# A change to a kernel

A Trainium2 kernel in raw Bass. Each change is traced through the code before it is run; then its result is given, and at the end why.

## The inputs

From the reference program:

~~~python
D_MODEL = 1024
BATCH = 1
SEQ = 1024
DEPTH = 1
CHUNK = 64
CONV_CH = D_MODEL // 2
CONV_WIDTH = 31
RET_HEADS = 8
RET_DV = (D_MODEL // 2) // RET_HEADS
RET_DK = RET_DV // 2
D_MIX = CONV_CH + RET_HEADS * RET_DV
N_MEM = 256
XATTN_HEADS = 4
XATTN_HEAD_DIM = D_MODEL // XATTN_HEADS
D_FF = 4 * D_MODEL
ROPE_BASE = 10000.0
EPS = 1e-6
IN_SPLITS = (CONV_CH, CONV_CH, RET_HEADS * RET_DK, RET_HEADS * RET_DK, RET_HEADS * RET_DV, RET_HEADS * RET_DV)
D_IN = sum(IN_SPLITS)
GRID_W = 64
CTX_LEN = 256
N_HEADS = 8
N_KV_HEADS = 2
HEAD_DIM = 64
GQA_GROUP = N_HEADS // N_KV_HEADS
ATT_WIDTH = N_HEADS * HEAD_DIM
KV_WIDTH = N_KV_HEADS * HEAD_DIM
CONV_WIDTH_2 = D_MODEL - ATT_WIDTH
CONV_GROUPS = 8
CONV_K = 3
WINDOW = 128
BLOCK = 128
ROPE_THETA = 10000.0
N_EXPERTS = 16
EC_CAPACITY_FACTOR = 2
D_EXPERT = 1024
IN_WIDTH = ATT_WIDTH + 2 * KV_WIDTH + 3 * CONV_WIDTH_2
_drawn_inputs = setup_inputs
def setup_inputs(seed=0):
    out = dict(first_inputs(seed))
    for name, value in second_inputs(seed + 1).items():
        if name != "x":
            out[name + "_2"] = value
    return out
def setup_inputs(seed=0):
    import zlib
    import numpy as np
    out = dict(_drawn_inputs(seed))
    spreads = {}
    factors = {'norm_mix_w': 2.868,
     'conv_b': 3.204,
     'conv_ln_w': 5.297,
     'conv_ln_b': 6.616,
     'ret_gn_w': 6.232,
     'norm_xattn_w': 8.0,
     'norm_mem_w': 8.0,
     'norm_mlp_w': 3.073,
     'ctx_2': 3.867,
     'b_ada_2': 4.615,
     'sink_2': 8.0,
     'g_ffn_2': 3.066}
    for name, (base, spread) in spreads.items():
        noise = np.random.default_rng([zlib.crc32(name.encode()), seed]).standard_normal(out[name].shape)
        drawn = base * np.exp(spread * noise) if base else spread * noise
        out[name] = __import__('jax').numpy.asarray(drawn.astype(out[name].dtype))
    for name, factor in factors.items():
        out[name] = (out[name] * factor).astype(out[name].dtype)
    return out
~~~

## The kernel

This version passes the check below. Parts that the changes do not touch are left out, as marked.

~~~python
from contextlib import ExitStack
import numpy as np
import concourse.bass as bass
from concourse import mybir
from concourse.alu_op_type import AluOpType as ALU
ACT = mybir.ActivationFunctionType
F32 = mybir.dt.float32
F32R = mybir.dt.float32r
BF16 = mybir.dt.bfloat16
I32 = mybir.dt.int32
U32 = mybir.dt.uint32
AX = mybir.AxisListType.X
P = 128
S = 1024
# ... lines 15 to 75 left out
def build(nc, x, mem, positions, norm_mix_w, w_in, conv_w, conv_b, conv_ln_w, conv_ln_b, ret_gn_w, w_out,
# ... lines 77 to 85 left out
    O_RAW, O_WH, O_WL = BASE, BASE + 16 * K, BASE + 32 * K
# ... lines 87 to 94 left out
    WL = at("w_lo", [P, 8, 512], F32R, O_WL)
# ... lines 96 to 107 left out
    CS = at("silu_c", [P, 2, 8], F32, o); o += 64
# ... lines 109 to 252 left out
    BK = [PAIR[i // 2][:, 512 * (i % 2):512 * (i % 2 + 1)] for i in range(8)]
    with ExitStack() as stack:
        def sem(name):
            return stack.enter_context(nc.semaphore(name))
        w_raw = [sem("w_raw0"), sem("w_raw1")]
        w_hi, w_ready, w_used = sem("w_hi_made"), sem("w_ready"), sem("w_used")
# ... lines 259 to 278 left out
        T_C = [plan(1, "a" if part == "b" else "d") for _, part, _ in CONV_ORDER][0]
# ... lines 280 to 284 left out
        for _ in range(NFB):
# ... lines 286 to 337 left out
        def split_hi(b, off=0, width=512, js=range(4)):
            for j in js:
# ... lines 340 to 346 left out
                nc.scalar.activation(WH[:, 2 * j:2 * j + 2, 0:width], raw[:, half, 2 * (j % 2):2 * (j % 2) + 2, 0:width],
                                     ACT.Copy).then_inc(w_hi, 1)
        def split_lo(b, off=0, width=512, js=range(4)):
            for j in js:
                nc.vector.wait_ge(w_hi, off * 4 + 4 * b + j + 1)
                nc.vector.tensor_tensor(WL[:, 2 * j:2 * j + 2, 0:width],
# ... lines 353 to 366 left out
        def gemm_tokens(b, n0, lo=0, hi=NT, before=None, after=None, lhs=None, rhs_cols=(0, 512), lhs_k=None, ends=True):
            for t in range(lo, hi):
# ... lines 369 to 376 left out
                for k in range(8):
                    if t == lo and k % 2 == 0:
                        nc.tensor.wait_ge(w_ready, 4 * b + k // 2 + 1)
                    m = mm3(acc(n)[:, 0:w], hi_of(k) if lhs_k else Lh[:, k, :], lo_of(k) if lhs_k else Ll[:, k, :], WH[:, k, rhs_cols[0]:rhs_cols[1]],
                            WL[:, k, rhs_cols[0]:rhs_cols[1]], k == 0, k == 7)
# ... lines 382 to 386 left out
        def gemm_features(b, n0, before=None, after=None, off=0):
            for m_ in range(8):
# ... lines 389 to 392 left out
                for k in range(8):
                    if m_ == 0 and k % 2 == 0:
                        nc.tensor.wait_ge(w_ready, off * 4 + 4 * b + k // 2 + 1)
                    m = mm3(acc(n0 + m_)[:, :], WH[:, k, c * P:(c + 1) * P], WL[:, k, c * P:(c + 1) * P],
# ... lines 397 to 404 left out
        def gemm_pair(b, n0, col, begins, ends, after=None):
            for m_ in range(4):
                c, h = pair_part(m_)
                wait_acc_free(n0 + m_)
                for k in range(8):
                    if begins and m_ == 0 and k % 2 == 0:
                        nc.tensor.wait_ge(w_ready, 4 * b + k // 2 + 1)
                    m = mm3(acc(n0 + m_)[:, :], WH[:, k, col + c * P:col + (c + 1) * P], WL[:, k, col + c * P:col + (c + 1) * P],
# ... lines 413 to 446 left out
        def norm_hi(i, dst):
            for hb in range(2):
                q = 2 * i + hb
                nc.scalar.wait_ge(nm_tp, q + 1)
                nc.scalar.activation(dst[:, 4 * hb:4 * hb + 4, :], BK[4 + q % 4][:, :].rearrange("p (c n) -> p c n", c=4),
                                     ACT.Copy).then_inc(nm_hi, 1)
# ... lines 453 to 476 left out
            if j >= 1:
                nc.scalar.wait_ge(pl_sd, j)
            nc.scalar.activation(junk[:, :], src, ACT.Square, accum_out=SS[:, 44 + j:45 + j]).then_inc(pl_sq, 1)
            nc.scalar.wait_ge(pl_sq, j + 1)
            nc.scalar.activation(SD[:, 44 + j:45 + j], SS[:, 44 + j:45 + j], ACT.Sqrt, bias=EPSC[:, 0:1],
                                 scale=1.0 / D).then_inc(pl_sd, 1)
        def plain_rows(j, rows):
            nc.vector.wait_ge(pl_sd, j + 1)
            dlink(nc.vector.reciprocal(RS[:, 44 + j:45 + j], SD[:, 44 + j:45 + j]))
            nc.vector.scalar_tensor_tensor(out=rows, in0=rows, scalar=RS[:, 44 + j:45 + j], in1=GF[:, :],
                                           op0=ALU.mult, op1=ALU.mult).then_inc(pl_x, 1)
        def key_blocks(y):
            return 5 if 0 < y // 8 < 7 else 4
        def probs_at(n):
            return PAIR[2][:, n * P:(n + 1) * P] if n < FRONT else PAIR[2][:, 512 + (n - FRONT) * P:512 + (n - FRONT + 1) * P]
        def front_probs(y):
            act, g = nc.scalar, y // 4
            act.wait_ge(at_t, y + 1)
            if g >= 2:
                act.wait_ge(at_o, g - 1)
            act.activation(PT4[:, g % 2, 0:FRONT, y % 4, :], PAIR[2][:, 0:FRONT * P].rearrange("p (n q) -> p n q", n=FRONT),
                           ACT.Copy).then_inc(at_ca, 1)
        def back_probs(y):
            dve, g, n = nc.vector, y // 4, key_blocks(y)
            dve.wait_ge(at_tb, y + 1)
            if g >= 2:
                dve.wait_ge(at_o, g - 1)
            dve.tensor_copy(PT4[:, g % 2, FRONT:n, y % 4, :],
                            PAIR[2][:, 512:512 + (n - FRONT) * P].rearrange("p (n q) -> p n q", n=n - FRONT)).then_inc(at_c, 1)
        def probs_of(x):
            return PB[x % len(PB)]
        def residual_act(b, n0, ni, last=True):
            split_hi(b + 1)
            for t in range(NT):
                if t == 7 and last:
                    split_hi(b + 2)
                if t >= 1:
                    norm_hi(ni + t - 1, a_hi(t - 1))
                nc.scalar.wait_ge(acc_dve, freed(n0 + 8 + t)[1])
                norm_stats(ni + t, X[:, t, :])
            norm_hi(ni + 7, a_hi(7))
        def residual_dve(b, n0, ni, gain_count, loaded=None):
            for half in range(2):
                if half == 1:
                    nc.vector.wait_ge(gain_in, gain_count)
                for t in range(NT):
                    if t == 7:
                        split_lo(b + half + 1)
                    n = n0 + 8 * half + t
                    if loaded:
                        nc.vector.wait_ge(loaded[t], 16)
                    nc.vector.wait_ge(acc_ready, n + 1)
                    xs = X[:, t, 512 * half:512 * (half + 1)]
                    nc.vector.tensor_tensor(xs, xs, acc(n), ALU.add).then_inc(acc_dve, 1)
                    if half == 1:
                        if t >= 1:
                            norm_lo(ni + t - 1, a_hi(t - 1), a_lo(t - 1))
                        norm_rows(ni + t, X[:, t, :])
            norm_lo(ni + 7, a_hi(7), a_lo(7))
        def residual_pe(b, n0, ni):
            gemm_tokens(b, n0)
            gemm_tokens(b + 1, n0 + 8, after=lambda t: norm_transpose(ni + t - 1) if t >= 1 else None)
        N_MIX, N_XAT, N_MEM, N_MLP = 0, 8, 16, 18
        N_B2, N_CTX, N_EXP = 26, 34, 36
        ADA_COLS = 6 * D // 512
        ADA_BOTH = 2
# ... lines 543 to 549 stand in the diff
        conv_n, conv_1 = sem("conv_ops_then_one_hot"), sem("conv_first_taps")
        ret_tp, ret_qx, ret_k, ret_kz = sem("ret_qk_T"), sem("ret_q_decayed"), sem("ret_k_copied"), sem("ret_kz")
        ret_s, ret_st, ret_y, ret_kv, ret_state = (sem(s) for s in ("ret_s", "ret_masked", "ret_y_sum", "ret_kv_sum", "ret_state_new"))
        ret_yg, ret_sq, ret_var, ret_sd, ret_yn, ret_ty, ret_hi, ret_lo = (
            sem(s) for s in ("ret_y_gated", "ret_sq", "ret_var", "ret_sd", "ret_yn", "ret_ty", "ret_hi", "ret_lo"))
        ret_gg, ret_in = sem("ret_gate_gained"), sem("ret_consts_in")
        ln_mean, ln_d, ln_sq, ln_var, ln_sd, ln_rstd, ln_yn, ln_silu, ln_hi, ln_lo = (
            sem("ln_" + s) for s in ("mean", "d", "sq", "var", "sd", "rstd", "yn", "silu", "hi", "lo"))
        x2_in = [sem(f"x_again{t}") for t in range(NT)]
        rows_in = sem("mem_and_ctx_rows_in")
        xa_s, xa_m, xa_e, xa_p, xa_t, xa_pt, xa_o, xa_hi, xa_lo = (
            sem("xa_" + s) for s in ("scores", "max_then_query_lo", "exp_then_query_hi", "probs", "probs_T_then_query_T",
                                     "copied_then_query_copied", "out", "hi", "lo"))
        qs_lo, qs_hi, qs_tp, qs_cp, QS0 = xa_m, xa_e, xa_t, xa_pt, 16
        u_sq, u_hi, u_lo = sem("hidden_squared"), sem("hidden_hi_made"), sem("hidden_lo_made")
        mod_in, gain_made = sem("mod_rows_in"), sem("gain_made")
        wr_in, gt2_in = sem("router_w_in"), sem("gate_row2_in")
        pl_sq, pl_sd, pl_x = sem("final_sum"), sem("final_rms"), sem("final_rows")
        x_saved = sem("x_saved")
        rt_tp, rt_cp, kz_zero = sem("rot_transposed"), sem("rot_copied"), sem("k_zeroed_then_slots")
        u2_pad, c2_n, c2_hi, c2_lo = sem("short_conv_pad_then_token_tiles"), sem("short_conv_ops_then_chosen"), sem("short_conv_hi"), sem("short_conv_lo")
        at_s, at_m, at_e, at_t, at_tb, at_c, at_ca, at_o = (
            sem("wa_" + s) for s in ("scores", "max", "exp", "probs_T_front", "probs_T_back", "copied_dve", "copied_act", "out_T"))
        FRONT = 3
        at_sx, at_es, at_rl, at_rt, at_rb, at_on, at_hi, at_lo = (
            sem("wa_" + s) for s in ("sink_sum", "sink_exp", "inverse", "inverse_T", "inverse_copied", "normed", "hi", "lo"))
        h2_out, x3_out = [sem("h2_out0"), sem("h2_out1")], sem("x3_out")
        x3_new, rt_r, rt_m, rt_e, rt_a, rt_at = (
            sem("router_" + s) for s in ("x", "sum", "max", "exp", "aff", "aff_T"))
        tk, tk_tp, tk_out = sem("smallest_chosen"), sem("smallest_chosen_T"), sem("chosen_out")
        sel_c, sel_r, sel_m, sel_p, oh_made, oh_done = vt_sb, trig, c_silu, kz_zero, conv_n, c2_n
        ew_in, ex_p, ex_hl = x_in[:6], sem("expert_w_pieces_used"), sem("ex_hidden_lo")
        xs_in, y_out = sem("expert_rows_in"), sem("expert_out_stored")
        ex_xl = sem("ex_rows_lo")
        W_SPLIT = 4 * (B_W2 + 2)
        POOL_LO = 3
        ex_xt, ex_xc, ex_sg, ex_he, ex_ht, ex_hc, ex_d, ex_y, ex_gv = (
            sem("ex_" + s) for s in ("rows_T", "rows_copied", "silu", "hidden", "hidden_T", "hidden_copied",
                                     "last_down", "out", "gate_col"))
        ex_u = sem("ex_last_up")
        LASTE = NE - 1
        def first_piece(e):
            return 8 + 12 * (e - 1)
        N15 = first_piece(LASTE)
        fin_out = sem("consts_then_final_out")
        BULK = [x_in[6], x_in[7], x_in[4], x_in[5], x_in[2], x_in[2], x_in[3], x_in[3]]
        BULK_COUNT = [32, 32, 272, 272, 304, 304, 304, 304]
        block = stack.enter_context(nc.Block())
        @block.sync
        def _(sp):
            for t in range(NT):
                sp.dma_start(X[:, t, :], x[0, tok(t), :]).then_inc(x_in[t], 16)
                if t == 0:
                    sp.dma_start(GAIN[:, :], norm_mix_w.partition_broadcast(P)).then_inc(cst_in, 16)
                    sp.dma_start(CST[:, CI:CI + P], consts[:, CI:CI + P]).then_inc(cst_in, 16)
                if t == 3:
                    for half in range(2):
                        src, w = w_source(0, half)
                        sp_load(0, half, src, w)
                    sp.dma_start(CST[:, CO:CPERS], consts[:, CO:CPERS]).then_inc(fin_out, 16)
            def load_blocks(first, last):
                for b in range(first, last):
                    for half in range(2):
                        src, w = w_source(b, half)
                        sp_load(b, half, src, w)
            load_blocks(1, B_WO)
# ... lines 616 to 681 left out
        def _(pool):
# ... lines 683 to 795 left out
            row(SCT[:, :], mod_d[0, 4 * D:5 * D], mod_in)
            pool.wait_ge(at_lo, 8)
            for t in range(NT):
                pool.memset(RSEL[:, t, :, 0], float(P * t)).then_inc(u2_pad, 1)
            row(GAIN[:, :], g_ffn_2[0], mod_in)
            row(SHIFT[:, :], mod_d[0, 3 * D:4 * D], mod_in)
            for t in range(NT):
                pool.dma_start(X[:, t, :], xsave_d[tok(t), :]).then_inc(x2_in[t], 16)
            pool.dma_start(WR[:, :, :], w_router_2[0].rearrange("(k p) n -> p k n", p=P)).then_inc(wr_in, 16)
            for t in range(NT):
                pool.wait_ge(x3_new, t + 1)
                pool.dma_start(acc_d[tok(t), :], X[:, t, :]).then_inc(x3_out, 16)
                pool.wait_ge(nm_xn, N_EXP + t + 1)
                pool.dma_start(h2_d[tok(t), :], XN[:, t % 2, :]).then_inc(h2_out[t % 2], 16)
            row(GT2[:, :], mod_d[0, 5 * D:6 * D], gt2_in)
            pool.wait_ge(x3_out, 16 * NT)
            pool.wait_ge(rt_a, NT)
            aff = AFFALL[:, :, 0:NE]
            pool.tensor_copy(RSEL[:, :, :, 2], aff).then_inc(sel_r, 1)
            pool.wait_ge(sel_r, 3)
            pool.tensor_tensor(GRST[:, :, :], aff, RSEL[:, :, :, 2], ALU.subtract).then_inc(sel_r, 1)
            pool.wait_ge(sel_r, 4)
            pool.tensor_copy(RSEL[:, :, :, 3], GRST[:, :, :]).then_inc(sel_r, 1)
            pool.wait_ge(sel_r, 5)
            pool.tensor_tensor(RSEL[:, :, :, 4], GRST[:, :, :], RSEL[:, :, :, 3], ALU.subtract).then_inc(sel_r, 1)
            for n in range(POOL_LO):
                slot, c = n // 2, slice(2 * (n % 2), 2 * (n % 2) + 2)
                pool.wait_ge(w_hi, W_SPLIT + n + 1)
                pool.tensor_tensor(EWL[slot][:, c, :], EW[slot][:, c, :], EWH[slot][:, c, :], ALU.subtract).then_inc(w_ready, 1)
            for n in range(2):
                pool.wait_ge(h2_out[n], 16 * (NT // 2))
            def gather(e):
                pool.wait_ge(ex_xt, e) if e else None
                pool.indirect_dma_start(XS[:, :], None, h2_d[:, :], bass.IndirectOffsetOnAxis(ap=GI[:, e:e + 1], axis=0)).then_inc(xs_in, 16)
            def scatter(e):
                pool.wait_ge(ex_y, e + 2)
                if e:
                    pool.wait_ge(y_out, 16 * e)
                pool.indirect_dma_start(acc_d[:, :], bass.IndirectOffsetOnAxis(ap=GI[:, e:e + 1], axis=0), YE[:, :], None,
                                        compute_op=ALU.add).then_inc(y_out, 16)
            pool.wait_ge(tk_out, 1)
            gather(0)
            row(GF[:, :], g_final_2, gain_in)
            pool.wait_ge(tk_out, 2)
            for e in range(1, 4):
                gather(e)
            for e in range(NE - 1):
                scatter(e)
                if e + 4 < NE:
                    pool.wait_ge(tk_out, 3 + e // 4)
                    gather(e + 4)
            pool.wait_ge(y_out, 16 * (NE - 1))
            pool.indirect_dma_start(XZ[:, :], None, acc_d[:, :], bass.IndirectOffsetOnAxis(ap=GI[:, NE - 1:NE], axis=0)).then_inc(xs_in, 16)
            pool.wait_ge(fin_out, 16 * NT + 16)
            pool.wait_ge(pl_x, 8 + NT + 1)
            pool.indirect_dma_start(out[0], bass.IndirectOffsetOnAxis(ap=GI[:, NE - 1:NE], axis=0), XZ[:, :], None).then_inc(y_out, 16)
        @block.scalar
        def _(act):
            act.wait_ge(pad_done, 1)
            act.activation(SD[:, 63:64], EPSC[:, 0:1], ACT.Sqrt)
            for t in range(NT):
                act.wait_ge(x_in[t], 16)
                norm_stats(N_MIX + t, X[:, t, :])
                if t >= 1 and t != 4:
                    norm_hi(N_MIX + t - 1, a_hi(t - 1))
                if t == 3:
# ... lines 862 to 870 stand in the diff
                    act.wait_ge(acc_ready, T_C + i + 1)
                    act.activation(YC[:, c, h * 512:(h + 1) * 512], acc(T_C + i)[:, :], ACT.Sigmoid).then_inc(acc_act, 1)
            def first_tap(i):
                c, part, h = CONV_ORDER[i]
                if part == "a":
                    act.wait_ge(acc_dve, freed(T_C + i)[1])
                    act.activation(YC[:, c, h * 512:(h + 1) * 512], U[:, c, h * 512:(h + 1) * 512], ACT.Identity,
                                   scale=VT[:, c, 0:1], bias=VT[:, c, 31:32]).then_inc(conv_1, 1)
            for i in range(7):
                sigmoid_half(i)
                first_tap(i)
            split_hi(1)
            for i in range(7, 14):
                sigmoid_half(i)
                first_tap(i)
                if i == 11:
                    act.wait_ge(trig, 1)
                    act.activation(CS1[:, :, :, :], ANK[:, :, :, :], ACT.Sin).then_inc(trig, 1)
            sigmoid_half(14)
            split_hi(2)
            first_tap(15)
            split_hi(3)
            for t in range(NT):
                if t == 7:
                    split_hi(4)
                act.wait_ge(acc_ready, T_V + t + 1)
                for h in range(HR):
                    c = slice(DV * h, DV * (h + 1))
                    i_ = act.activation(V[:, t, c], acc(T_V + t)[:, c], ACT.Copy, accum_out=VS[:, 0, h:h + 1])
                alink(i_)
                alink(act.activation(VS[:, 1, :], VS[:, 0, :], ACT.Copy, scale=-1.0 / DV))
                for h in range(HR):
                    c = slice(DV * h, DV * (h + 1))
                    i_ = act.activation(V[:, t, c], acc(T_V + t)[:, c], ACT.Identity, bias=VS[:, 1, h:h + 1])
                i_.then_inc(acc_act, 1)
            for t in range(NT):
                act.wait_ge(acc_ready, T_G + t + 1)
                act.activation(G[:, t, :], acc(T_G + t)[:, :], ACT.Silu).then_inc(acc_act, 1)
            def ret_copy(t):
                act.wait_ge(ret_tp, t + 1)
                if t >= 2:
                    act.wait_ge(ret_s, t - 1)
                if t >= 3:
                    act.wait_ge(ret_qx, t - 2)
                act.activation(QKT[:, t % 2, :, :], BK[4][:, :].rearrange("p (g n) -> p g n", g=4), ACT.Copy)
                if t >= 1:
                    act.wait_ge(ret_s, t)
                for j in range(2):
                    i_ = act.activation(QBD[:, :, j, :], BK[4][:, 0:2 * P].rearrange("p (g n) -> p g n", g=2), ACT.Copy,
                                        scale=RGQ[:, 2 + j:3 + j])
                i_.then_inc(ret_k, 1)
            def ret_hi_copy(t):
                act.wait_ge(ret_ty, t + 1)
                act.activation(AH[:, 4:8, tok(t)], BACK[:, :].rearrange("p (c n) -> p c n", c=4), ACT.Copy).then_inc(ret_hi, 1)
            def half(tile, h):
                return tile[:, :, 512 * h:512 * (h + 1)]
            def ln_square(h):
                act.wait_ge(ln_d, h + 1)
                act.activation(half(SQ, h), half(YC, h), ACT.Square).then_inc(ln_sq, 1)
            def ln_sqrt(h):
                act.wait_ge(ln_var, h + 1)
                act.activation(SDL[:, h * 512:(h + 1) * 512], LNB[:, :], ACT.Sqrt, bias=EPSC[:, 0:1]).then_inc(ln_sd, 1)
            def ln_out(h):
                act.wait_ge(ln_yn, h + 1)
                for c in range(4):
                    i_ = act.activation(SQ[:, c, 512 * h:512 * (h + 1)], YC[:, c, 512 * h:512 * (h + 1)], ACT.Silu,
# ... lines 937 to 939 left out
                act.activation(half(CH, h), half(SQ, h), ACT.Copy).then_inc(ln_hi, 1)
# ... lines 941 to 965 left out
            def query_copy(qb, m, n):
                h, c = m // 4, m % 4
                act.wait_ge(acc_ready, n + 1)
                act.activation(QT[:, 4 * qb + c, h * 512:(h + 1) * 512], acc(n), ACT.Copy).then_inc(acc_act, 1)
# ... lines 970 to 975 left out
            for kb in range(2):
                for c in range(4):
# ... lines 978 to 981 left out
                    act.activation(KX[:, 4 * kb + c, :], acc(n)[:, 0:MEM], ACT.Copy).then_inc(acc_act, 1)
            for vb in range(2):
                for m in range(2):
# ... lines 985 to 988 left out
                    act.activation(VX[:, m, 512 * vb:512 * (vb + 1)], acc(n), ACT.Copy).then_inc(acc_act, 1)
# ... lines 990 to 993 left out
            for u in range(16 + 2):
# ... lines 995 to 1002 left out
                if 1 <= u <= 16:
# ... lines 1004 to 1007 left out
                    act.activation(PT[:, w % 2, :, :], BK[6 + w % 2].rearrange("p (c n) -> p c n", c=4), ACT.Copy).then_inc(xa_pt, 1)
                if u >= 2:
# ... lines 1010 to 1012 left out
                    act.activation(AH[:, 4 * hp:4 * hp + 4, tok(t)], BK[w % 4].rearrange("p (c n) -> p c n", c=4),
                                   ACT.Copy).then_inc(xa_hi, 1)
            residual_act(B_XO, T_XO, N_MLP)
            def hidden_hi(m, f):
                h, c = m // 4, m % 4
                act.wait_ge(u_sq, f * 8 + m + 1)
                act.activation(UH[:, c, h * 512:(h + 1) * 512], UF[:, m % 2, :], ACT.Copy).then_inc(u_hi, 1)
# ... lines 1020 to 1029 left out
            def mod_copy(f, i, first=False):
# ... lines 1031 to 1034 left out
                act.activation(MODB[rows, i, :], BK[6 + i][rows, :], ACT.Copy).then_inc(mod_made, 1)
# ... lines 1036 to 1062 left out
            def key_copy(j):
# ... lines 1064 to 1069 left out
                act.activation(KHH[:, :, i_], ps[:, 0:2 * P].rearrange("p (v n) -> p v n", v=2), ACT.Copy)
                act.activation(KLO[0:64, 0, i_], ps[0:64, 2 * P:3 * P], ACT.Copy)
                act.activation(KLO[64:128, 1, i_], ps[64:128, 2 * P:3 * P], ACT.Copy).then_inc(rt_cp, 1)
# ... lines 1073 to 1077 left out
            for m in range(8):
# ... lines 1079 to 1084 left out
                act.activation(U2[:, c, 1 + h * 512:1 + (h + 1) * 512], acc(T_CG + m), ACT.Copy).then_inc(acc_act, 1)
                if m < 2:
                    key_copy(8 + m)
            def query_hi(t):
# ... lines 1089 to 1091 left out
                for kv in range(2):
                    i_ = act.activation(query_parts(t, kv)[0], query_rows(t)[:, 4 * kv:4 * kv + 4, :], ACT.Copy)
                i_.then_inc(qs_hi, 1)
            def query_copy2(t, kv, bank):
                act.wait_ge(qs_tp, QS0 + 2 * t + kv + 1)
                act.activation((AL if kv else AH)[:, 0:4, tok(t)], BK[bank].rearrange("p (c n) -> p c n", c=4),
                               ACT.Copy).then_inc(qs_cp, 1)
            def conv_hi(h):
                act.wait_ge(acc_dve, freed(T_BG + 5 + 2 * h)[1])
                act.activation(AH[:, 4:8, 512 * h:512 * (h + 1)], C2[:, :, 512 * h:512 * (h + 1)], ACT.Copy).then_inc(c2_hi, 1)
# ... lines 1102 to 1113 left out
            for v in range(64 + 16):
# ... lines 1115 to 1137 left out
                if v >= 12 and (v - 12) % 8 == 0 and v < 64 + 12:
# ... lines 1139 to 1142 left out
                    act.activation(RLT[:, :], BK[6 + (t + 1) % 2][:, :], ACT.Copy).then_inc(at_rb, 1)
                if v >= 16 and (v - 16) % 8 == 0 and v < 64 + 16:
                    t = (v - 16) // 8
                    act.wait_ge(at_on, t + 1)
                    act.activation(AH[:, 0:4, tok(t)], OTN[:, :].rearrange("p (c n) -> p c n", c=4), ACT.Copy).then_inc(at_hi, 1)
# ... lines 1148 to 1152 left out
            def h2_copy(t):
                for hb in range(2):
# ... lines 1155 to 1158 left out
                    act.activation(HTR[:, t % 2, 4 * hb:4 * hb + 4, :], BK[4 + q % 2].rearrange("p (c n) -> p c n", c=4),
                                   ACT.Copy).then_inc(nm_hi, 1)
# ... lines 1161 to 1172 left out
            def w_piece_hi(n, slot, j, ring, e):
# ... lines 1174 to 1177 left out
                act.activation(EWH[ring][:, 2 * j:2 * j + 2, :], EW[slot][:, 2 * j:2 * j + 2, :], ACT.Copy).then_inc(w_hi, 1)
            def expert_rows_hi(e):
                act.wait_ge(ex_xt, e + 1)
                act.activation(XTH[:, :, :], PAIR[3][:, :].rearrange("p (c n) -> p c n", c=8), ACT.Copy).then_inc(ex_xc, 1)
            def expert_silu(e, gate_end):
# ... lines 1183 to 1185 left out
                act.activation(SG[:, :], PAIR[0][:, :], ACT.Silu).then_inc(ex_sg, 1)
            def expert_hidden_hi(e):
                act.wait_ge(ex_ht, e + 1)
                act.activation(HTH[:, :, :], PAIR[3][:, :].rearrange("p (c n) -> p c n", c=8), ACT.Copy).then_inc(ex_hc, 1)
            for n in range(2):
                w_piece_hi(n, 0, n, 0, 0)
            for n in range(2):
                act.wait_ge(h2_out[n], 16 * (NT // 2))
            for n in range(2):
                w_piece_hi(2 + n, 1, n, 1, 0)
            act.wait_ge(x3_out, 16 * NT)
            for n in range(2):
                w_piece_hi(4 + n, 2, n, 2, 0)
            expert_rows_hi(0)
            w_piece_hi(6, 3, 0, 0, 0)
            w_piece_hi(7, 3, 1, 0, 0)
            expert_silu(0, 4)
            w_piece_hi(8, 0, 0, 1, 1)
            w_piece_hi(9, 0, 1, 1, 1)
            w_piece_hi(10, 1, 0, 2, 1)
            w_piece_hi(11, 1, 1, 2, 1)
            expert_rows_hi(1)
            w_piece_hi(12, 2, 0, 0, 1)
            w_piece_hi(13, 2, 1, 0, 1)
            def expert_act(e, first=False):
                n = 12 * (e - 1) + 8
                if not first:
                    w_piece_hi(n + 4, 2, 0, 0, e)
                    w_piece_hi(n + 5, 2, 1, 0, e)
                expert_hidden_hi(e - 1)
                w_piece_hi(n + 6, 3, 0, 1, e)
                w_piece_hi(n + 7, 3, 1, 1, e)
                w_piece_hi(n + 8, 4, 0, 2, e - 1)
                w_piece_hi(n + 9, 4, 1, 2, e - 1)
                expert_silu(e, n + 4)
                w_piece_hi(n + 10, 5, 0, 0, e - 1)
                w_piece_hi(n + 11, 5, 1, 0, e - 1)
                w_piece_hi(n + 12, 0, 0, 1, e + 1)
                w_piece_hi(n + 13, 0, 1, 1, e + 1)
                expert_rows_hi(e + 1)
                w_piece_hi(n + 14, 1, 0, 2, e + 1)
                w_piece_hi(n + 15, 1, 1, 2, e + 1)
            expert_act(1, first=True)
            with act.Fori(2, NE - 1) as e:
                expert_act(e)
            w_piece_hi(N15 + 4, 4, 0, 0, LASTE - 1)
            w_piece_hi(N15 + 5, 4, 1, 0, LASTE - 1)
            expert_hidden_hi(LASTE - 1)
            w_piece_hi(N15 + 6, 5, 0, 1, LASTE - 1)
            w_piece_hi(N15 + 7, 5, 1, 1, LASTE - 1)
            w_piece_hi(N15 + 8, 2, 0, 2, LASTE)
            w_piece_hi(N15 + 9, 2, 1, 2, LASTE)
            expert_silu(LASTE, N15 + 4)
            act.activation(SD[:, 63:64], EPSC[:, 0:1], ACT.Sqrt)
            w_piece_hi(N15 + 10, 3, 0, 0, LASTE)
            w_piece_hi(N15 + 11, 3, 1, 0, LASTE)
            w_piece_hi(N15 + 12, 0, 0, 1, NE)
            w_piece_hi(N15 + 13, 0, 1, 1, NE)
            w_piece_hi(N15 + 14, 1, 0, 2, NE)
            w_piece_hi(N15 + 15, 1, 1, 2, NE)
            for half in range(2):
                act.wait_ge(ex_ht, LASTE + half + 1)
                act.activation(HTH[:, 4 * half:4 * half + 4, :], BK[6 + half].rearrange("p (c n) -> p c n", c=4),
                               ACT.Copy).then_inc(ex_hc, 1)
            for t in range(NT):
                act.wait_ge(BULK[t], BULK_COUNT[t])
                plain_stats(8 + t, XB[:, t, :], JB)
            act.wait_ge(ex_y, NE + 2)
# ... lines 1254 to 1259 stand in the diff
                if t >= 1 and t != 4:
                    norm_lo(N_MIX + t - 1, a_hi(t - 1), a_lo(t - 1))
                if t == 3:
                    split_lo(0, js=(0,))
                    norm_lo(N_MIX + 3, a_hi(3), a_lo(3))
                    split_lo(0, js=(1, 2, 3))
                if t == 5:
                    dve.wait_ge(vec_in, 16 * 9)
                    dve.wait_ge(c_tp, 2)
                    dve.tensor_copy(VT[:, :, :], BK[3][:, 64:212].rearrange("p (c r) -> p c r", c=4)).then_inc(vt_sb, 1)
            norm_lo(N_MIX + 7, a_hi(7), a_lo(7))
            dve.wait_ge(fin_out, 16)
            dve.tensor_scalar(NSINK[:, :], SINK[:, :], -1.0, None, ALU.mult)
            dve.tensor_copy(IDB[:, :], IDN)
            dve.tensor_copy(MKB[:, :, :], CST[:, CM:CM + 2 * P].rearrange("p (a n) -> p a n", a=2)).then_inc(vt_sb, 1)
            def angles():
                dlink(dve.tensor_copy(POSF[:, :], POS[:, :]))
                dlink(dve.tensor_tensor(ANG[:, :, :], POSF[:, :].unsqueeze(2).to_broadcast([P, NT, 16]),
                                        CST[:, CF:CF + 16].unsqueeze(1).to_broadcast([P, NT, 16]), ALU.mult))
                TWO_PI = 2 * np.pi
                c1 = 6.28125
                c2 = float(np.round((TWO_PI - c1) * 2 ** 18) / 2 ** 18)
                c3 = float(TWO_PI - c1 - c2)
                for n, (turn, back) in enumerate(((0.25, np.pi / 2), (0.0, 0.0))):
                    a = ANK[:, n, :, :]
                    kk = RT[:, n, 0:128].rearrange("p (t f) -> p t f", t=NT)
                    dlink(dve.tensor_scalar(kk, ANG[:, :, :], float(1 / TWO_PI), float(turn), ALU.mult, ALU.add))
                    dlink(dve.tensor_scalar(kk, kk, MAGIC, None, ALU.add))
                    dlink(dve.tensor_scalar(kk, kk, MAGIC, None, ALU.subtract))
                    dlink(dve.scalar_tensor_tensor(out=a, in0=kk, scalar=-c1, in1=ANG[:, :, :], op0=ALU.mult, op1=ALU.add))
                    dlink(dve.scalar_tensor_tensor(out=a, in0=kk, scalar=-c2, in1=a, op0=ALU.mult, op1=ALU.add))
                    dlink(dve.scalar_tensor_tensor(out=a, in0=kk, scalar=-c3, in1=a, op0=ALU.mult, op1=ALU.add))
                    dlink(dve.tensor_scalar(a, a, float(back), None, ALU.add))
                    dlink(dve.tensor_scalar(kk, a, float(1 / TWO_PI), MAGIC, ALU.mult, ALU.add))
                    dlink(dve.tensor_scalar(kk, kk, MAGIC, None, ALU.subtract))
                    dlink(dve.scalar_tensor_tensor(out=a, in0=kk, scalar=-TWO_PI, in1=a, op0=ALU.mult, op1=ALU.add))
                    dlink(dve.tensor_scalar(a, a, 3.1415925, None, ALU.min))
                    dlink(dve.tensor_scalar(a, a, -3.1415925, None, ALU.max))
                dve.tensor_copy(POSF[:, 0:1], POS[:, 0:1]).then_inc(trig, 1)
            dve.wait_ge(pad_done, 2)
            def gated_half(i):
                c, part, h = CONV_ORDER[i]
                if part == "a":
                    dve.wait_ge(acc_act, freed(T_C + i - 1)[1])
                    dve.wait_ge(acc_ready, T_C + i + 1)
                    dve.tensor_tensor(U[:, c, PADT + h * 512:PADT + (h + 1) * 512], acc(T_C + i)[:, :],
                                      YC[:, c, h * 512:(h + 1) * 512], ALU.mult).then_inc(acc_dve, 1)
            taps_done = [[1, 1] for _ in range(4)]
            last_tap = [[0, 0] for _ in range(4)]
            taps_n = [0, -1]
            def conv_tap(c, halves):
                j = taps_done[c][halves[0]]
                lo, n = 512 * halves[0], 512 * len(halves)
                src, dst = U[:, c, j + lo:j + lo + n], YC[:, c, lo:lo + n]
                if j == 1:
                    i1 = max(i for i, (cc, part, h) in enumerate(CONV_ORDER) if cc == c and part == "a" and h in halves)
                    dve.wait_ge(conv_1, i1 // 2 + 1)
                else:
                    dve.wait_ge(conv_n, max(last_tap[c][h] for h in halves))
                dve.scalar_tensor_tensor(out=dst, in0=src, scalar=VT[:, c, j:j + 1], in1=dst, op0=ALU.mult, op1=ALU.add
                                         ).then_inc(conv_n, 1)
                taps_n[0] += 1
                taps_n[1] = c
                for h in halves:
                    last_tap[c][h] = taps_n[0]
                    taps_done[c][h] += 1
            def conv_taps(n, channels):
                for _ in range(n):
                    left = [c for c in channels if taps_done[c][0] < TAPS]
                    conv_tap(min(left, key=lambda c_: (c_ == taps_n[1], taps_done[c_][0])), (0, 1))
            def half_taps(n, channels, h):
                for _ in range(n):
# ... lines 1332 to 1485 left out
            def ada_piece(f, i, both, first=False):
# ... lines 1487 to 1492 left out
                for k in (kk, kk + 1):
                    for v in vs:
                        w, sums = ADR[:, i % 2, k % 2, :], ADS[:, blk, v, :]
                        if k == 0:
                            ins = dve.tensor_scalar(sums, w, CS[:, v, k:k + 1], None, ALU.mult)
                        else:
                            dve.wait_ge(ada_n, done + (len(vs) * (k - 1) + v + 1))
                            ins = dve.scalar_tensor_tensor(out=sums, in0=w, scalar=CS[:, v, k:k + 1], in1=sums,
# ... lines 1501 to 1836 left out
                    one_hot(c)
                w_piece_lo(n + 11, 5, 1, 0)
                if sums is not None:
                    chosen(sums, sums + 4, 4)
                w_piece_lo(n + 12, 0, 0, 1)
                expert_hidden(e, n + 8)
                w_piece_lo(n + 13, 0, 1, 1)
                expert_rows_lo(e + 1)
                w_piece_lo(n + 14, 1, 0, 2)
                w_piece_lo(n + 15, 1, 1, 2)
                for c in hots[1:]:
                    one_hot(c)
                expert_y(e, n + 12, first)
            expert_dve(1, first=True, hots=(8, 9))
            expert_dve(2, hots=(10, 11))
            expert_dve(3, hots=(12, 13), sums=8)
            expert_dve(4, hots=(14, 15))
            expert_dve(5, sums=12)
            with dve.Fori(6, NE - 1) as e:
                expert_dve(e)
            w_piece_lo(N15 + 4, 4, 0, 0)
            w_piece_lo(N15 + 5, 4, 1, 0)
            expert_hidden_lo(LASTE - 1)
            w_piece_lo(N15 + 6, 5, 0, 1)
            w_piece_lo(N15 + 7, 5, 1, 1)
            w_piece_lo(N15 + 8, 2, 0, 2)
            w_piece_lo(N15 + 9, 2, 1, 2)
            w_piece_lo(N15 + 10, 3, 0, 0)
            expert_y(LASTE, N15 + 8)
            w_piece_lo(N15 + 11, 3, 1, 0)
            w_piece_lo(N15 + 12, 0, 0, 1)
            dve.wait_ge(ex_sg, NE)
            dve.wait_ge(ex_ht, LASTE)
            def last_hidden(half):
                c = slice(512 * half, 512 * (half + 1))
                dve.wait_ge(ex_u, half + 1)
                dve.tensor_tensor(HE[:, c], SG[:, c], PAIR[1][:, c], ALU.mult).then_inc(ex_he, 1)
            last_hidden(0)
            w_piece_lo(N15 + 13, 0, 1, 1)
            w_piece_lo(N15 + 14, 1, 0, 2)
            last_hidden(1)
            for half in range(2):
                dve.wait_ge(ex_hc, LASTE + half + 1)
                dve.tensor_tensor(HTL[:, 4 * half:4 * half + 4, :], BK[6 + half].rearrange("p (c n) -> p c n", c=4),
                                  HTH[:, 4 * half:4 * half + 4, :], ALU.subtract).then_inc(ex_hl, 1)
            w_piece_lo(N15 + 15, 1, 1, 2)
            dve.wait_ge(ex_y, NE)
            dve.tensor_copy(GVC[:, :], GV[:, NE - 1:NE]).then_inc(ex_gv, 1)
            dve.wait_ge(ex_gv, NE)
            dve.wait_ge(gain_in, 64)
            def last_rows(half):
                cols = slice(512 * half, 512 * (half + 1))
                dve.wait_ge(ex_d, half + 1)
                dlink(dve.scalar_tensor_tensor(out=YE[:, cols], in0=PAIR[2][:, cols], scalar=GVC[:, 0:1], in1=GT2[:, cols],
                                               op0=ALU.mult, op1=ALU.mult))
                dve.tensor_tensor(XZ[:, cols], XZ[:, cols], YE[:, cols], ALU.add).then_inc(ex_y, 1)
            for t in range(3):
                plain_rows(8 + t, XB[:, t, :])
            dve.wait_ge(xs_in, 16 * NE + 16)
            last_rows(0)
            for t in range(3, 6):
                plain_rows(8 + t, XB[:, t, :])
            last_rows(1)
            for t in range(6, NT):
                plain_rows(8 + t, XB[:, t, :])
# ... lines 1902 to 1910 stand in the diff
                m = pe.transpose(BK[3][:, 64 + 37 * c:64 + 37 * (c + 1)], VEC[:, c * P:(c + 1) * P], CST[0:37, CI:CI + 37])
            m.then_inc(c_tp, 1)
            for i, (c, part, h) in enumerate(CONV_ORDER):
                b, n = c // 2, T_C + i
# ... lines 1915 to 1921 stand in the diff
                    pe.wait_ge(nm_lo, 16)
                wait_acc_free(n)
                col = (256 if part == "b" else 0) + P * (c % 2)
                for k in range(8):
                    if i % 8 == 0 and k % 2 == 0:
                        pe.wait_ge(w_ready, 4 * b + k // 2 + 1)
                    m = mm3(acc(n)[:, :], WH[:, k, col:col + P], WL[:, k, col:col + P],
                            AH[:, k, h * 512:(h + 1) * 512], AL[:, k, h * 512:(h + 1) * 512], k == 0, k == 7)
                    if i % 8 == 7 and k in (1, 3, 5):
                        m.then_inc(w_used, 1)
                m.then_inc(acc_ready, 1)
                if i < 2:
                    norm_transpose(N_MIX + 4 + 2 * i)
                    norm_transpose(N_MIX + 5 + 2 * i)
            pe.wait_ge(fin_out, 16)
            gemm_tokens(2, T_QK)
            gemm_tokens(3, T_V)
            def ret_T(t):
                if t == 0:
                    pe.wait_ge(acc_dve, freed(T_QK + 7)[1])
                else:
                    pe.wait_ge(ret_k, t)
                for n in range(4):
                    m = pe.transpose(BK[4][:, n * P:(n + 1) * P], QK[:, t, n * P:(n + 1) * P], IDN)
                m.then_inc(ret_tp, 1)
            def ret_scores(t):
                pe.wait_ge(ret_k, t + 1)
                if t >= 1:
                    pe.wait_ge(ret_st, t)
                for g in range(2):
                    for a in range(2):
                        rows = slice(64 * a, 64 * a + 64)
                        m = pe.matmul(BK[a][:, 256 * g:256 * (g + 1)], QKT[rows, t % 2, 2 + g, :],
                                      QBD[rows, g, :, :].rearrange("p j n -> p (j n)"), start=True, stop=True, skip_group_check=True)
                m.then_inc(ret_s, 1)
            def ret_keys(t):
                pe.wait_ge(ret_kz, t + 1)
                pe.wait_ge(ret_state, t + 1)
                for h in range(HR):
                    r = h % 4
                    m = pe.matmul(KVB[DK * r:DK * (r + 1), 256 * (h // 4) + DV * r:256 * (h // 4) + DV * (r + 1)], KZ[:, t % 2, DK * h:DK * (h + 1)],
                                  V[:, t, DV * h:DV * (h + 1)], start=True, stop=True, skip_group_check=True)
                m.then_inc(ret_kv, 1)
            def ret_sum(t):
                if t >= 1:
                    pe.wait_ge(ret_qx, t)
                    pe.wait_ge(ret_state, t + 1)
                if t == 1:
                    pe.wait_ge(ln_d, 2)
                if t >= 2:
                    pe.wait_ge(ret_yg, t - 1)
                if t >= 1:
                    for g in range(2):
                        pe.matmul(y_bank(t)[:, 256 * g:256 * (g + 1)], QX[:, t % 2, g, :], STATE[:, g, :], start=(g == 0), stop=False,
                                  skip_group_check=True)
                pe.wait_ge(ret_st, t + 1)
                for h in range(HR):
                    m = pe.matmul(y_bank(t)[:, DV * h:DV * (h + 1)], ST[:, t % 2, h, :], V[:, t, DV * h:DV * (h + 1)],
                                  start=(t == 0 and h == 0), stop=(h == HR - 1), skip_group_check=True)
                m.then_inc(ret_y, 1)
            def ret_back(t):
                pe.wait_ge(ret_yn, t + 1)
                if t == 0:
                    pe.wait_ge(ln_d, 1)
                else:
                    pe.wait_ge(ret_lo, t)
# ... lines 1988 to 2039 left out
            for kb in range(2):
                b = B_KV + kb
                for c in range(4):
                    n = T_MK + 4 * kb + c
                    wait_acc_free(n)
                    for k in range(8):
                        if c == 0 and k % 2 == 0:
                            pe.wait_ge(w_ready, 4 * b + k // 2 + 1)
                        m = mm3(acc(n)[:, 0:MEM], WH[:, k, c * P:(c + 1) * P], WL[:, k, c * P:(c + 1) * P], MTH[:, k, :],
# ... lines 2049 to 2111 left out
            def mlp_block(f, after=None, first=False, both=None, ada_first=False):
# ... lines 2113 to 2116 left out
                for q in range(16):
# ... lines 2118 to 2124 left out
                    for k in range(4):
# ... lines 2126 to 2128 left out
                        m = mm3(acc(n), UH[:, k, tok(t)], UL[:, k, tok(t)], WH[:, ch, :], WL[:, ch, :], k == 0, k == 3)
# ... lines 2130 to 2307 left out
            def turn_over(n):
                pe.wait_ge(w_hi, W_SPLIT + 1)
                for _ in range(n):
# ... lines 2311 to 2420 left out
~~~

## The check

Each version is built for the chip and then run in the instruction-level simulator with its race detector on. The run must end, and the outputs must be finite and agree with the reference within bounds. A version can fail by a data race, a semaphore race, a deadlock, NaN or inf, wrong values, a read of memory that it has not written, or a refusal by the build. The simulator fills memory that was never written with NaN and refuses most reads of bytes that still belong to an earlier tile. The race detector takes semaphore waits and drains, with what follows from them, as order. Queue order serves between TensorE's matmuls and transposes, except in the row-tile case below; on another engine it does not order a compute instruction's write after an earlier compute instruction's read, whatever the distance. It also counts as data races, when nothing orders them, two engines on one PSUM bank and 32-partition quadrant, reads included; two matmuls from different row tiles of one tiling mode into one bank and quadrant; and two Pool instructions in which different Q7 cores both read or both write the same 16 partitions, the cores being counted from each operand's start partition. A wait on an engine's compute instruction covers its earlier compute instructions. Most reads of SBUF or PSUM bytes last written under another tensor's name are refused, padding included.

## Change 1, to the kernel above

~~~diff
--- before.py
+++ after.py
@@ -543,7 +543,8 @@
         ada_in = [sem("ada_in0"), sem("ada_in1")]
         bias_in, mod_made, mod_out = sem("bias_in"), sem("mod_made"), [sem("mod_out0"), sem("mod_out1")]
         ada_n, ada_free, ada_acc = sem("ada_products"), sem("ada_piece_used"), sem("ada_acc")
-        c_tp, c_silu = sem("c_transposed"), sem("c_silu_then_masks")
+        c_tp, c_raw, c_silu = sem("c_transposed"), sem("c_copied"), sem("c_silu_then_masks")
+        warm = sem("first_operand_set")
         vt_sb = sem("vectors_then_ones_ready")
         pad_done = sem("pad_done")
         trig = sem("trig_then_token_gates_ready")
@@ -862,9 +863,11 @@
                     split_hi(0, js=(0,))
                     norm_hi(N_MIX + 3, a_hi(3))
                     split_hi(0, js=(1, 2, 3))
+                    act.wait_ge(c_tp, 1)
+                    act.activation(CS[:, :, :], BK[2][:, 0:16].rearrange("p (a k) -> p a k", a=2), ACT.Copy).then_inc(c_raw, 1)
             norm_hi(N_MIX + 7, a_hi(7))
-            act.wait_ge(c_tp, 1)
-            act.activation(CS[:, :, :], BK[2][:, 0:16].rearrange("p (a k) -> p a k", a=2), ACT.Silu).then_inc(c_silu, 1)
+            act.wait_ge(c_raw, 1)
+            act.activation(CS[:, :, :], CS[:, :, :], ACT.Silu).then_inc(c_silu, 1)
             def sigmoid_half(i):
                 c, part, h = CONV_ORDER[i]
                 if part == "b":
@@ -1254,6 +1257,7 @@
             plain_stats(8 + NT, XZ[:, :], JB)
         @block.vector
         def _(dve):
+            dve.memset(WL[:, 0, :].bitcast(F32), 1.0).then_inc(warm, 1)
             dve.wait_ge(cst_in, 32)
             for t in range(NT):
                 norm_rows(N_MIX + t, X[:, t, :])
@@ -1902,9 +1906,16 @@
             plain_rows(8 + NT, XZ[:, :])
         @block.tensor
         def _(pe):
+            def unread(n):
+                for _ in range(n):
+                    pe.matmul(BK[1][:, :], WL[:, 0, 0:P], WL[:, 0, :], start=True, stop=True)
+            pe.wait_ge(warm, 1)
+            unread(14)
             pe.wait_ge(cst_in, 32)
             for t in range(4):
                 norm_transpose(N_MIX + t)
+                if t < 3:
+                    unread(4)
             pe.wait_ge(vec_in, 16 * 9)
             pe.transpose(BK[2][:, 0:16], C8[:, :], CST[0:16, CI:CI + 16]).then_inc(c_tp, 1)
             for c in range(4):
@@ -1915,7 +1926,7 @@
                 if i == 0:
                     pe.wait_ge(nm_lo, 8)
                 if i == 2:
-                    pe.wait_ge(c_silu, 1)
+                    pe.wait_ge(c_raw, 1)
                 if i == 3:
                     pe.wait_ge(vt_sb, 1)
                 if i == 4:
~~~

### Trace

1. The hunks in order.
- Semaphores: `c_raw` and `warm` are added. `c_silu` keeps its name.
- Scalar: at `t == 3`, a wait on `c_tp` and a copy of `BK[2][:, 0:16]` into `CS`, incrementing `c_raw`. After `norm_hi(N_MIX + 7, ...)`, a wait on `c_raw` and an in-place Silu of `CS`.
- Vector: a first memset of `WL[:, 0, :]`, seen as F32, to 1.0, incrementing `warm`.
- Tensor: `unread(n)` reads `WL[:, 0, 0:P]` and `WL[:, 0, :]` and writes `BK[1]`. It runs 14 times before the first transposes and 4 times after each of t = 0, 1, 2.
- Tensor, `i == 2`: waits on `c_raw` instead of `c_silu`.

2. Semaphores. Each new one has a single increment: `c_raw` goes 0 to 1 from ScalarE and `warm` goes 0 to 1 from VectorE. Waits are at 1. No clear or second producer is printed for either, so no wait can be met by the wrong increment. The total number of semaphores cannot be formed from the printed lines.

3. `CS`. Is the copy in place before Silu reads it? `act.wait_ge(c_raw, 1)` stands directly before `act.activation(CS[:, :, :], CS[:, :, :], ACT.Silu)`, which orders the write before the read on the same engine. The input and output cover the same elements. `c_silu` still rises by one at the Silu, so its later readers and the reuse `sel_m = c_silu` see the same count.

4. `BK[2]`. The conv item `i == 2` is guarded for the bank in which the transposed c vector lies. Its only reader is now the ScalarE copy, and `c_raw` fires when that copy completes. The Silu no longer reads PSUM. The `i == 2` wait on `c_raw` therefore protects the bank. While the copy reads `BK[2]`, PE writes `BK[3]` (the VEC transposes) and then the accumulators of i = 0 and 1, with `i == 2` held back. That closes.

5. Does the new ScalarE wait at `t == 3` form a cycle? `c_tp` reaches 1 after `norm_transpose(N_MIX + 3)` and `vec_in` at 144. The transposes of tile 3 need the normalised rows from `norm_rows(N_MIX + 3, ...)`, which VectorE issues before its own `split_lo` at t = 3, and the ScalarE statistics for tile 3, issued at the head of the same trip. They write banks 6 and 7 (q = 6, 7; `BK[4 + q % 4]`). Those banks were used by q = 2, 3 of tile 1, whose `norm_hi` and `norm_lo` ran in trip 2. The wait is placed after `norm_hi(N_MIX + 3, a_hi(3))` and after the split_hi calls, so VectorE can progress too. The issue of the `vec_in` loads is left out. Nothing printed makes them wait for ScalarE, so no cycle shows.

6. Operand legality of the fill. VectorE writes 512 4-byte elements per partition in SBUF. PE reads exactly `WL[:, 0, :]`, 128 columns stationary and 512 moving. The output is 512 fp32 in one bank, as the Trainium skill's PSUM page permits. The bytes are written under the name `w_lo` before `warm` fires, and PE waits for it. No NaN is read. Whether the builder objects to an F32R operand filled through an F32 view is not settled by any printed line, and the Trainium skill does not say.

7. `BK[1]`. The scratch results are never read. The next PE write there is a conv accumulator, and TensorE matmuls complete in program order, by the Trainium skill's TensorE page. Its group starts with `k == 0` as the start flag, so the scratch is overwritten. VectorE's first read of `BK[1]` comes only after `acc_ready`. The transposes for tiles 0 to 3 go to banks 4 to 7. That closes.

8. `WL`, write after read. Who overwrites `WL[:, 0, :]` next, and is that write after all 26 scratch matmuls? VectorE at `t == 3` issues `split_lo(0, js=(0,))`. With b = 0, off = 0, j = 0 it is:
`nc.vector.wait_ge(w_hi, off * 4 + 4 * b + j + 1)`, i.e. `w_hi >= 1`, then a write of `WL[:, 0:2, 0:512]`. This contains every byte that `unread` reads.

9. What does `w_hi >= 1` imply about PE? It is raised by ScalarE's `split_hi(0, js=(0,))` at t = 3. Before it in ScalarE order stands `norm_hi(N_MIX + 2, a_hi(2))`, from `if t >= 1 and t != 4`. For i = 2 its waits are `nm_tp >= 5` and `nm_tp >= 6`. The value 6 is reached when the second half of tile 2's transposes completes. PE's order is:
- unread(14)
- transposes of tile 0 (nm_tp 1, 2), unread(4)
- transposes of tile 1 (3, 4), unread(4)
- transposes of tile 2 (5, 6), unread(4)
- transposes of tile 3 (7, 8)

So `nm_tp >= 6` covers the first 14 and the groups after tiles 0 and 1. The four after tile 2 are issued after the increment to 6 and are not covered.

10. Could another wait cover the last four? The scratch matmuls carry no increment. The first PE increment after them is `nm_tp` 7, from tile 3. The first printed ScalarE wait for 7 is `norm_hi(N_MIX + 3, a_hi(3))`, which stands after `split_hi(0, js=(0,))` and so after `w_hi` 1. On VectorE, `norm_lo(N_MIX + 2, ...)` precedes the split and concerns tile 2. `norm_lo(N_MIX + 3, ...)` follows it. `norm_rows(N_MIX + 3, ...)` writes row buffer `XN[:, 1, :]`, whose previous user is tile 1, so any reuse wait needs only tile 1's transposes. It also must complete before tile 3 can be transposed, so it cannot itself depend on them.

11. The ScalarE waits inside `split_hi`, lines 340 to 346, are left out. For b = 0 `WH`, which `split_hi` writes, has no earlier user: `w_used` is first raised in the conv loop at `i % 8 == 7`, long after, and a wait on it here would stall the passing code. `acc_ready` and `c_tp` are likewise raised only after tile 3. A wait on `nm_tp` 7 there has no purpose in a weight split that predates the scratch matmuls. The raw load comes from the sync queue at its t == 3, after X loads, with no PE wait printed. So there is no order between PE's four reads after tile 2 and VectorE's write at `split_lo(0, js=(0,))`.

12. The remaining parts j = 1, 2, 3 write `WL[:, 2:8, :]`, which the scratch does not read. VectorE's memset is before the split through `warm`, PE and `nm_tp`, so that pair is ordered.

13. Weighing. The values would be unharmed, since the scratch product is discarded, and the counts close. The fault is the unordered pair on `WL[:, 0, :]`: PE reads in the `unread(4)` after t = 2 against VectorE's write at t = 3. It exists whatever the timing, because the detector goes by waits. The F32R fill is another doubt, and no line supports a refusal. The forecast is a data race.

Verdict before the run: it fails with a data race (chance of passing: 12 in 100).

### Result

The version failed with a data race.

~~~text
RaceCondition: Single-core race (core 0)
WRITE(w_lo_51) without proper synchronization with prior op READ(w_lo_51) which is PE instruction #50, but this WRITE is only synchronized with PE instructions through #46.
Prior Instruction I-7163 :  PE Matmult out=[dt.float32@banks01_set+512:[[1024, 128], [1, 512]]] in=[dt.float32r@w_lo_51_set:[[4096, 128], [1, 512]], dt.float32r@w_lo_51_set:[[4096, 128], [1, 128]]] start_tensor_calc=True stop_tensor_calc=True tile_size=(128, 128) tile_position=(0, 0) 
Current Instruction I-3327 : DVE TensorTensor wait:S[w_hi_made]>=1 out=[dt.float32r@w_lo_51_set:[[4096, 128], [1, 1024]]] in=[dt.float32@w_raw_49_set:[[4096, 128], [1, 1024]], dt.float32r@w_hi_50_set:[[4096, 128], [1, 1024]]] op=AluOpType.subtract  update:S[w_ready]++1
~~~

## Trying a fix

Steps 8 to 11 found this. `w_lo_51` is `WL`, I-3327 is `split_lo(0, js=(0,))`, and PE #47 to #50 are the `unread(4)` after tile 2, beyond the covered #46. VectorE needs a later PE count: `nm_tp` 7 already exists and needs no new increment.

~~~diff
--- before.py
+++ after.py
@@ -1265,4 +1265,5 @@
                     norm_lo(N_MIX + t - 1, a_hi(t - 1), a_lo(t - 1))
                 if t == 3:
+                    dve.wait_ge(nm_tp, 7)
                     split_lo(0, js=(0,))
                     norm_lo(N_MIX + 3, a_hi(3), a_lo(3))
~~~

The increment to 7 belongs to tile 3's first transpose group, behind every scratch matmul in PE order, so the wait orders all their reads before the write. `norm_rows(N_MIX + 3, ...)` and the `norm_lo` of tiles 1 and 2 precede it on VectorE, so no cycle shows. The increment to 8 and later ones follow the counted ones on PE. The left-out waits of `norm_transpose` and a second fault, hidden by this race, are the remaining risks. Chance of passing: 87 in 100.

The patched version passed the check.

The run confirms that a wait on `nm_tp` at 7 closes the race and brings no deadlock or wrong value; it was not run on a chip. The patch cures the fault by real order and keeps the whole change. It asks slightly more than the reads need: the first low split now also waits for tile 3's first transposes.

## Why change 1 failed

The rule is the check's: only waits and drains, with what follows from them, order a write after another engine's read. A wait on an engine's compute instruction covers that one and its earlier compute instructions, with what they had waited for, but not its later ones. Before the change, no printed PE instruction read `WL` ahead of the first split, so `w_hi` alone was enough there.

On a chip the unordered accesses exist too, but the code discards the product: the first conv group in `BK[1]` opens with `k == 0` as start. So only the checker objects as far as outputs go; not run on a chip.

The trace in hindsight. The forecast of the trace was right, for the right cause. Steps 8 to 10 decided it: the `w_hi` wait covers tile 2's transposes, but not "The four after tile 2".

Step 11 rested on left-out lines of `split_hi`; the message settles that no hidden wait closed the gap. Step 5 left the `vec_in` loads unseen and step 2 could not total the semaphores; the patched version keeps both and passes. It also keeps an F32 fill of the F32R tile, which settles step 6's doubt for this build. Step 4 took the bank of `i == 2` partly on trust.

To carry over. When warm-up matmuls without increments read a borrowed buffer, find the first later write to any of those bytes and check that the waits or drains before it reach past the last dummy on PE, not just past the transposes before it.
